# A change to a kernel

A Trainium2 kernel in Tile. Each change is traced through the code before it is run; then its result is given, and at the end why.

## The inputs

From the reference program:

~~~python
D_MODEL = 1024
BATCH = 1
SEQ = 512
DEPTH = 2
A_HEADS = 4
A_HEAD_DIM = 128
D_A = A_HEADS * A_HEAD_DIM
CHUNK = 128
B_GROUPS = 4
D_B = D_MODEL - D_A
B_CONV = 3
D_IN_AB = 2 * D_A + 3 * D_B
D_RNN = D_MODEL
LRU_HEADS = 8
LRU_HEAD_DIM = D_RNN // LRU_HEADS
C_CONV = 4
LRU_C = 8.0
N_GROUPS = 4
EXPERTS_PER_GROUP = 8
N_EXPERTS = N_GROUPS * EXPERTS_PER_GROUP
TOP_K = 2
D_EXPERT = 512
MOE_BLOCK = 128
N_EVEN = (DEPTH + 1) // 2
N_ODD = DEPTH // 2
EPS = 1e-6
kernel_name = "hybrid_gmlp_shortconv_rglru_hmoe"
_drawn_inputs = setup_inputs
def setup_inputs(seed: int = 0) -> dict:
    key = jax.random.key(seed)
    ks = jax.random.split(key, 26)
    def nrm(k, shape, scale):
        return jax.random.normal(k, shape, jnp.float32) * scale
    a8 = jax.random.uniform(ks[17], (N_ODD, D_RNN), jnp.float32, 0.9, 0.999)
    a_base = a8 ** (1.0 / LRU_C)
    c_lambda = jnp.log(a_base) - jnp.log1p(-a_base)
    return {
        "x": nrm(ks[0], (BATCH, SEQ, D_MODEL), 1.0),
        "norm_mix_g": 1.0 + nrm(ks[1], (DEPTH, D_MODEL), 0.05),
        "norm_ffn_g": 1.0 + nrm(ks[2], (DEPTH, D_MODEL), 0.05),
        "norm_final_g": 1.0 + nrm(ks[3], (D_MODEL,), 0.05),
        "ab_w_in": nrm(ks[4], (N_EVEN, D_MODEL, D_IN_AB), D_MODEL ** -0.5),
        "a_ln_g": 1.0 + nrm(ks[5], (N_EVEN, D_A), 0.05),
        "a_ws": nrm(ks[6], (N_EVEN, A_HEADS, CHUNK, CHUNK), CHUNK ** -0.5),
        "a_ws_b": 1.0 + nrm(ks[7], (N_EVEN, A_HEADS, CHUNK), 0.1),
        "b_conv_w": nrm(ks[8], (N_EVEN, B_CONV, D_B), B_CONV ** -0.5),
        "ab_w_out": nrm(ks[9], (N_EVEN, D_A + D_B, D_MODEL), (D_A + D_B) ** -0.5),
        "c_w_in": nrm(ks[10], (N_ODD, D_MODEL, 2 * D_RNN), D_MODEL ** -0.5),
        "c_conv_w": nrm(ks[11], (N_ODD, C_CONV, D_RNN), C_CONV ** -0.5),
        "c_conv_b": nrm(ks[12], (N_ODD, D_RNN), 0.01),
        "c_w_a": nrm(ks[13], (N_ODD, LRU_HEADS, LRU_HEAD_DIM, LRU_HEAD_DIM), LRU_HEAD_DIM ** -0.5),
        "c_b_a": nrm(ks[14], (N_ODD, D_RNN), 0.01),
        "c_w_x": nrm(ks[15], (N_ODD, LRU_HEADS, LRU_HEAD_DIM, LRU_HEAD_DIM), LRU_HEAD_DIM ** -0.5),
        "c_b_x": nrm(ks[16], (N_ODD, D_RNN), 0.01),
        "c_lambda": c_lambda,
        "c_w_out": nrm(ks[18], (N_ODD, D_RNN, D_MODEL), D_RNN ** -0.5),
        "moe_w_rg": nrm(ks[19], (DEPTH, D_MODEL, N_GROUPS), D_MODEL ** -0.5),
        "moe_b_rg": nrm(ks[20], (DEPTH, N_GROUPS), 0.01),
        "moe_w_re": nrm(ks[21], (DEPTH, D_MODEL, N_EXPERTS), D_MODEL ** -0.5),
        "moe_b_re": nrm(ks[22], (DEPTH, N_EXPERTS), 0.01),
        "moe_w_gate": nrm(ks[23], (DEPTH, N_EXPERTS, D_MODEL, D_EXPERT), D_MODEL ** -0.5),
        "moe_w_up": nrm(ks[24], (DEPTH, N_EXPERTS, D_MODEL, D_EXPERT), D_MODEL ** -0.5),
        "moe_w_down": nrm(ks[25], (DEPTH, N_EXPERTS, D_EXPERT, D_MODEL), D_EXPERT ** -0.5),
    }
def setup_inputs(seed=0):
    import zlib
    import numpy as np
    out = dict(_drawn_inputs(seed))
    spreads = {}
    factors = {'c_b_a': 31.624, 'c_b_x': 8.0, 'moe_b_rg': 6.356, 'moe_b_re': 3.293}
    for name, (base, spread) in spreads.items():
        noise = np.random.default_rng([zlib.crc32(name.encode()), seed]).standard_normal(out[name].shape)
        drawn = base * np.exp(spread * noise) if base else spread * noise
        out[name] = __import__('jax').numpy.asarray(drawn.astype(out[name].dtype))
    for name, factor in factors.items():
        out[name] = (out[name] * factor).astype(out[name].dtype)
    return out
~~~

## The kernel

This version passes the check below. Parts that the changes do not touch are left out, as marked.

~~~python
from collections import deque
from contextlib import ExitStack
import concourse.bass as bass
import concourse.tile as tile
from concourse import mybir
from concourse._compat import with_exitstack
F32 = mybir.dt.float32
F32R = mybir.dt.float32r
BF = mybir.dt.bfloat16
I32 = mybir.dt.int32
U32 = mybir.dt.uint32
AF = mybir.ActivationFunctionType
OP = mybir.AluOpType
AX = mybir.AxisListType
ENG = mybir.EngineType
P = 128
T = 512
NT = 4
D = 1024
NJ = 8
NE = 32
CAP = 64
NPAIR = NE // 2
NQ = NPAIR // 2
NOV = 16
NPT = NPAIR + NOV // 2
EPS = 1e-6
RING = 9
AHEAD = 5
BIG = 1.0e6
LOW = -3.0e38
@with_exitstack
def hybrid_trunk(ctx: ExitStack, tc: tile.TileContext, x, norm_mix_g, norm_ffn_g, norm_final_g,
# ... lines 34 to 38 left out
    V, A, G, TE, SY = nc.vector, nc.scalar, nc.gpsimd, nc.tensor, nc.sync
    cons = ctx.enter_context(tc.tile_pool(name="cons", bufs=1))
    ringp = ctx.enter_context(tc.tile_pool(name="ring", bufs=RING))
    big = ctx.enter_context(tc.tile_pool(name="big", bufs=1))
    ps = ctx.enter_context(tc.tile_pool(name="ps", bufs=1, space=bass.MemoryType.PSUM))
    ctx.enter_context(tc.manual_schedule())
    def bank(i, name, shape=(P, 512), dtype=F32):
        return ps.tile(list(shape), dtype, tag=f"b{i}", name=name)
    def f(ap):
        return ap.bitcast(F32)
    stream = []
    def units(kind, u, src, slot="w"):
        n = src.shape[1] * src.shape[2] // 2048
        k = src.shape[1] // n
        for i in range(n):
            stream.append((kind, u, src[:, i * k:(i + 1) * k, :], slot))
    def moe_stream(l):
        slots = ["D1"] + ["w"] * RING + ["D0"]
        n = 0
        for i in range(NPAIR):
            for w, k in ((moe_w_gate, NJ), (moe_w_up, NJ), (moe_w_down, 4)):
                for s in range(2):
                    for e in (2 * i, 2 * i + 1):
                        units("moe", e, w[l, e].rearrange("(p j) f -> p j f", j=k)[:, s * k // 2:(s + 1) * k // 2, :],
                              slots[n % len(slots)])
                        n += 1
    Y0 = (4, 5, 6, 7, 0, 1, 2, 3)
    Y1 = tuple(range(NJ))
    def blocks_of(w):
        return w.rearrange("(j p) f -> p j f", p=P)
# ... lines 69 to 75 left out
    for u in (2, 3, 0, 1):
        units("wi1", u, c_w3[:, :, u * 512:(u + 1) * 512])
        if u == 2:
            stream.append(("wax", 0, [w[0].rearrange("h i j -> i h j") for w in (c_w_a, c_w_x)], "C1"))
    for u in range(2):
        units("wo1", u, c_o3[:, :, u * 512:(u + 1) * 512])
    moe_stream(1)
    ring, aside = deque(), deque()
# ... lines 84 to 86 left out
    def prefetch():
        while pos[0] < stop_at[0] and free[stream[pos[0]][3]]:
            _, _, src, slot = stream[pos[0]]
            pos[0] += 1
            free[slot] -= 1
            pool = ringp if slot == "w" else big
            if isinstance(src, list):
                t = pool.tile([P, len(src), src[0].shape[1], src[0].shape[2]], F32, tag=slot, name="w")
                for i, part in enumerate(src):
                    SY.dma_start(t[:, i], part)
            else:
                t = pool.tile([P, src.shape[1], src.shape[2]], F32, tag=slot, name="w")
                SY.dma_start(t, src)
            if slot == "C1":
                aside.append(t)
            else:
                ring.append((t, slot))
    def take(kind, u):
        while stream[pos[1]][3] == "C1":
            pos[1] += 1
        k, v, _, _ = stream[pos[1]]
        assert (k, v) == (kind, u), (k, v, kind, u)
        pos[1] += 1
        t, slot = ring.popleft()
        used.append(slot)
        return t
    used = deque()
    def done(n=1):
        for _ in range(n):
            free[used.popleft()] += 1
        prefetch()
    bg = deque()
    def later(fn, cost=0.6, must=True):
        bg.append((fn, cost, must))
    def pump(budget):
        while bg and budget > 0:
            fn, cost, _ = bg.popleft()
            fn()
            budget -= cost
    def flush():
        while any(must for _, _, must in bg):
            bg.popleft()[0]()
    def buf(k, shape, name, dtype=F32):
        return big.tile([P, *shape], dtype, tag=f"q{k}", name=name)
    rows0 = cons.tile([NJ, P], F32, name="rows0")
    SY.dma_start(rows0, norm_mix_g[0].rearrange("(m p) -> m p", p=P))
    xin = [big.tile([P, 2, D], F32, tag=f"C{i}", name="xin") for i in range(2)]
# ... lines 134 to 136 left out
    rows = cons.tile([P, P], F32, name="rows")
# ... lines 138 to 149 left out
    ji = big.tile([P, P], I32, tag="t21", name="ji")
    G.iota(ji, pattern=[[1, P]], base=0, channel_multiplier=-1)
    iota = cons.tile([P, 256], F32, name="iota")
    G.iota(iota, pattern=[[1, 256]], base=0, channel_multiplier=0, allow_small_or_imprecise_dtypes=True)
    pidx = cons.tile([P, NPT], F32, name="pidx")
    G.iota(pidx, pattern=[[P, NPT]], base=0, channel_multiplier=1, allow_small_or_imprecise_dtypes=True)
    prow = cons.tile([P, NPT + 1], F32, name="prow")
    G.iota(prow, pattern=[[P, NPT + 1]], base=0, channel_multiplier=0, allow_small_or_imprecise_dtypes=True)
    ident = cons.tile([P, P], F32, name="ident")
    V.tensor_scalar(ident, ji, 0.0, None, op0=OP.is_equal)
    one = cons.tile([P, 1], F32, name="one")
    V.memset(one, 1.0)
    dummy = cons.tile([P, 1], F32, name="dummy")
    def warm(func):
        A.activation(dummy, one, func)
    warm(AF.Sqrt)
    gcol = cons.tile([P, 2, NJ], F32, name="gcol")
    ws = big.tile([P, NT, P], F32, tag="t20", name="ws")
    wr = cons.tile([P, 2, NJ, 36], F32, name="wr")
    upper = cons.tile([P, P], BF, name="upper")
    ones = cons.tile([P, P], BF, name="ones")
    e64 = cons.tile([P, NE], BF, name="e64")
    lim = cons.tile([P, NE], F32, name="lim")
    rank4 = cons.tile([P, 4], F32, name="rank4")
    cols = cons.tile([P, P], F32, name="cols")
    bw = big.tile([P, NT, P], F32, tag="sm1", name="bw")
    wst = big.tile([P, NT, P], F32, tag="sm2", name="wst")
    lc = cons.tile([P, 2, 8], F32, name="lc")
    half = cons.tile([P, 16], F32, name="half")
# ... lines 179 to 190 left out
    def late_constants():
        G.affine_select(ws, ws, pattern=[[0, NT], [-1, P]], compare_op=OP.is_ge, fill=0.0, base=0,
                        channel_multiplier=1)
        V.tensor_scalar(upper, ji, 0.0, None, op0=OP.is_gt)
        V.memset(ones, 1.0)
        V.tensor_scalar(e64, iota[:, 0:NE], float(CAP), ident[:, 0:1], op0=OP.mult, op1=OP.mult)
        V.tensor_scalar(lim, iota[:, 0:NE], float(CAP), float(CAP), op0=OP.mult, op1=OP.add)
        V.tensor_scalar(rank4, iota[:, 0:4], -1.0, 4.0, op0=OP.mult, op1=OP.add)
# ... lines 199 to 214 left out
    def lambda_constants(part):
        if part == 0:
            lam["q"] = big.tile([P, 6, 8], F32, tag="lam", name="q")
        ab, ex, w, w2, acc, lo = (lam["q"][:, k] for k in range(6))
        v = cols[:, 72:80]
        if part == 0:
            V.tensor_scalar(ab, v, -1.0, None, op0=OP.mult)
            V.tensor_tensor(ab, ab, v, op=OP.min)
            A.activation(ex, ab, AF.Exp)
            warm(AF.Silu)
            V.tensor_scalar(half, cols[:, 56:72], 0.5, None, op0=OP.mult)
        elif part == 1:
# ... lines 227 to 233 left out
        else:
            for k in (9, 7, 5, 3):
                V.scalar_tensor_tensor(acc, acc, 1.0 / k, w2, op0=OP.add, op1=OP.mult)
            V.scalar_tensor_tensor(acc, acc, 1.0, w, op0=OP.add, op1=OP.mult)
            V.tensor_scalar(lo, v, 0.0, -2.0, op0=OP.min, op1=OP.mult)
            V.scalar_tensor_tensor(lc[:, 0], acc, 4.0, lo, op0=OP.mult, op1=OP.add)
            V.tensor_scalar(lc[:, 1], lc[:, 0], -2.0, None, op0=OP.mult)
    xT = big.tile([P, NJ, T], F32, tag="xres", name="xT")
    def gain_row(r, b0, tag):
        g = big.tile([P, D], F32, tag=tag, name="gain")
        for s in range(2):
            pg = bank(b0 + s, f"pg{s}")
            for i in range(4):
                TE.matmul(pg[:, i * P:(i + 1) * P],
                          ident[:, r + 4 * s + i:r + 4 * s + i + 1].to_broadcast([P, P]), rows,
                          start=True, stop=True)
            A.copy(g[:, s * 512:(s + 1) * 512], pg)
        return g
    def rstd_of(ss, n=NT):
        ms = big.tile([P, 3, n], F32, tag="ms", name="ms", bufs=4)
        V.tensor_scalar(ms[:, 0], ss, 1.0 / D, EPS, op0=OP.mult, op1=OP.add)
        return rsqrt(ms)
    def rsqrt(ms):
        y, t = ms[:, 2], ms[:, 1]
        A.activation(t, ms[:, 0], AF.Sqrt)
        V.reciprocal(y, t)
        V.tensor_tensor(t, y, y, op=OP.mult)
        V.scalar_tensor_tensor(t, t, -0.5, ms[:, 0], op0=OP.mult, op1=OP.mult)
        V.scalar_tensor_tensor(y, t, 1.5, y, op0=OP.add, op1=OP.mult)
        return y
    def square_sums(o, sq, first, last):
        for c in range(NT):
            TE.matmul(o[:, c:c + 1], sq[:, c * P:(c + 1) * P], one, start=first and c == 0,
                      stop=last and c == NT - 1)
    class Normed:
        def __init__(self, rstd, gains, b):
            self.hh = big.tile([P, NJ, T], F32R, tag="A", name="hh")
            self.hl = big.tile([P, NJ, T], F32R, tag="B", name="hl")
            self.gains = gains
            self.row = bank(b, "prow")
            for c in range(NT):
                TE.transpose(self.row[:, c * P:(c + 1) * P], rstd[:, c:c + 1].to_broadcast([P, P]), ident)
            self.h = {}
        def make(self, j):
            if j < NJ:
                h = self.h[j] = buf(j % 2, (T,), "h")
                V.scalar_tensor_tensor(h, xT[:, j, :], self.gains[:, j:j + 1], self.row, op0=OP.mult, op1=OP.mult)
                A.copy(self.hh[:, j, :], h)
            if j:
                V.tensor_tensor(self.hl[:, j - 1, :], self.h[j - 1], f(self.hh)[:, j - 1, :], op=OP.subtract)
        def begin(self):
            self.make(0)
            self.make(1)
            for j in range(2, NJ + 1):
                later(lambda j=j: self.make(j), 1.9)
    def transposed_input():
        pt = bank(0, "pg0", (P, NJ))
        TE.transpose(pt, rows0, ident[0:NJ, 0:NJ])
        gains = cons.tile([P, NJ], F32, name="gains0")
        V.tensor_copy(gains, pt)
        ss = big.tile([P, NT], F32, tag="ss", name="ss")
        for c in range(NT):
            xc = xin[c // 2][:, c % 2, :]
            for s in range(2):
                pt = bank(1 + (2 * c + s) % 4, "pxt", (P, 4, P))
                for i in range(4):
                    TE.transpose(pt[:, i, :], xc[:, (4 * s + i) * P:(4 * s + i + 1) * P], ident)
                V.tensor_copy(xT[:, 4 * s:4 * s + 4, c * P:(c + 1) * P], pt)
            junk = big.tile([P, D], F32, tag="JK"[c % 2], name="junk")
            A.activation(junk, xc, AF.Square, accum_out=ss[:, c:c + 1])
        return Normed(rstd_of(ss), gains, 5)
    par = [0]
    def split(w, lo):
        par[0] += 1
        shape = [P, *w.shape[1:]]
        wh = big.tile(shape, F32R, tag=f"w{par[0] % 2}", name="wh")
        wl = big.tile(shape, F32R, tag=f"w{par[0] % 2 + 2}", name="wl")
        A.copy(wh, w)
        lo.tensor_tensor(wl, w, f(wh), op=OP.subtract)
        return wh, wl
    first = {}
    def ahead(kind, u, lo=V):
        w = take(kind, u)
        first[kind, u] = w, split(w[:, 0, :], lo)
    def unit(kind, u, b0, step, budget=1.9, begin=lambda: None, lo=V, then=lambda: None):
        o = [bank(b0 + m, f"pu{m}") for m in range(4)]
        if (kind, u) not in first:
            ahead(kind, u, lo)
        w, nxt = first.pop((kind, u))
        begin()
        for j in range(NJ):
            wh, wl = nxt
            if j + 1 < NJ:
                if j % 4 == 3:
                    w = take(kind, u)
                nxt = split(w[:, (j + 1) % 4, :], lo)
            else:
                then()
            if j % 4 == 3:
                done()
            step(o, wh, wl, j, j == 0, j == NJ - 1)
            pump(budget)
        flush()
        return o
    def first_out(kind):
        w = take(kind, 0)
        first[kind, 0] = w, split(w[:, :, 0:P], V)
    def columns_of(n):
        def step(o, wh, wl, j, first, last):
            for i, (a, b) in enumerate(((wh, n.hh), (wh, n.hl), (wl, n.hh))):
                for m in range(4):
                    TE.matmul(o[m], a[:, m * P:(m + 1) * P], b[:, j, :], start=first and i == 0, stop=last and i == 2)
        return step
    def rows_of(n):
        def step(o, wh, wl, j, first, last):
            for i, (a, b) in enumerate(((n.hh, wh), (n.hl, wh), (n.hh, wl))):
                for c in range(NT):
                    TE.matmul(o[c], a[:, j, c * P:(c + 1) * P], b, start=first and i == 0, stop=last and i == 2)
        return step
    class Y:
        def __init__(self):
            self.parts = {}
        def part(self, tag, n, i):
            if tag not in self.parts:
                self.parts[tag] = big.tile([P, n, T], F32R, tag=tag, name="y")
            return self.parts[tag][:, i, :]
        def hi(self, j):
            return self.part(f"C{j // 4}", 4, j % 4)
        def lo(self, j):
            return self.part("D0", 4, j) if j < 4 else self.part("JK"[j // 2 - 2], 2, j % 2)
        def put(self, j, y, lo=V):
            A.copy(self.hi(j), y)
            lo.tensor_tensor(self.lo(j), y, f(self.hi(j)), op=OP.subtract)
    def mixer0():
        n = transposed_input()
        y = Y()
        step = columns_of(n)
        o = unit("wi0", 3, 0, step, 2.0, n.begin, then=lambda: ahead("wi0", 4))
        late_constants()
        gc = [buf(m, (T,), "gc") for m in range(4)]
        z = [buf(4 + m, (T + 2,), "z") for m in range(4)]
        for m in range(4):
            V.memset(z[m][:, 0:2], 0.0)
        for m in range(4):
            later(lambda m=m, o=o: A.copy(gc[m], o[m]), 0.3)
        later(columns, 0.6)
        later(lambda: warm(AF.Gelu_apprx_tanh), 0.1)
        o = unit("wi0", 4, 4, step, then=lambda: ahead("wi0", 1))
        def conv(m, k):
            if k == 0:
                V.tensor_scalar(gc[m], z[m][:, 0:T], cols[:, m:m + 1], None, op0=OP.mult)
            else:
                V.scalar_tensor_tensor(gc[m], z[m][:, k:k + T], cols[:, 4 * k + m:4 * k + m + 1], gc[m],
                                       op0=OP.mult, op1=OP.add)
        for m in range(4):
            later(lambda m=m, o=o: V.tensor_tensor(z[m][:, 2:], o[m], gc[m], op=OP.mult))
        for m in range(4):
            for k in range(3):
                later(lambda m=m, k=k: conv(m, k))
        o = unit("wi0", 1, 0, rows_of(n), 2.4, then=lambda: ahead("wi0", 2))
        vn = [buf(4 + c, (T,), "vn") for c in range(NT)]
        st = big.tile([P, NT, 6], F32, tag="st", name="st")
        mv = big.tile([P, NT, 2], F32, tag="mv", name="mv")
        ms = big.tile([P, 3, NT], F32, tag="ms0", name="ms")
        def vstat(c, o=o):
            A.activation(vn[c], o[c], AF.Gelu_apprx_tanh)
            V.bn_stats(st[:, c, :], vn[c])
            V.bn_aggr(mv[:, c, :], st[:, c, :])
        def vnorm():
            V.tensor_scalar(ms[:, 0], mv[:, :, 1], 1.0, EPS, op0=OP.mult, op1=OP.add)
            r = rsqrt(ms)
            for c in range(NT):
                V.tensor_scalar(vn[c], vn[c], mv[:, c, 0:1], r[:, c:c + 1], op0=OP.subtract, op1=OP.mult)
            warm(AF.Gelu_apprx_tanh)
        for c in range(NT):
            later(lambda c=c: vstat(c), 0.7)
        later(vnorm, 1.9)
        o = unit("wi0", 2, 4, step, then=lambda: ahead("wi0", 0))
        mixed = [buf(4 + m, (T,), "mixed") if m < 0 else None for m in range(4)]
        mx = {}
        def gate_b(m, o=o):
            V.tensor_tensor(gc[m], o[m], gc[m], op=OP.mult)
        def mix(m):
            mx[m] = bank(4 + m, f"mx{m}")
            for c in range(NT):
                TE.matmul(mx[m][:, c * P:(c + 1) * P], vn[c][:, m * P:(m + 1) * P], wst[:, m, :],
                          start=True, stop=True)
        def bias(m):
            mixed[m] = buf(4 + m, (T,), "mixed")
            V.scalar_tensor_tensor(mixed[m].rearrange("p (c t) -> p c t", c=NT),
                                   mx[m].rearrange("p (c t) -> p c t", c=NT), cols[:, 12 + m:13 + m],
                                   bw[:, m:m + 1, :].to_broadcast([P, NT, P]), op0=OP.mult, op1=OP.add)
        for m in range(4):
            later(lambda m=m: gate_b(m))
        for m in range(4):
            later(lambda m=m: mix(m), 0.1)
        for m in range(4):
            later(lambda m=m: bias(m))
        for m in range(4):
            later(lambda m=m: y.put(4 + m, gc[m]))
        o = unit("wi0", 0, 0, step, then=lambda: first_out("wo0"))
        def gated(m, o=o):
            if m < 4:
                ug = buf(2 + m % 2, (T,), "ug")
                A.activation(ug, o[m], AF.Gelu_apprx_tanh)
                V.tensor_tensor(mixed[m], mixed[m], ug, op=OP.mult)
            if m:
                y.put(m - 1, mixed[m - 1])
        for m in range(5):
            later(lambda m=m: gated(m), 1.2)
        return y
    def mixer1(rstd):
        n = Normed(rstd, cols[:, 88:96], 4)
        y = Y()
        step = columns_of(n)
        tags = ("t20", "t21", "sm1", "sm2")
        wax = []
        def recurrence(h0, o):
            hs = range(h0, h0 + 4)
            if h0:
                d1 = big.tile([P, 4, T], F32, tag="D1", name="xc")
                xc = {h: d1[:, h - h0, :] for h in hs}
            else:
                jk = [big.tile([P, 2, T], F32, tag=t, name="xc") for t in "JK"]
                xc = {h: jk[h // 2][:, h % 2, :] for h in hs}
            tr, ti, tt = {}, {}, {}
            def conv(h):
                m = h - h0
                A.activation(xc[h], o[m], AF.Identity, scale=cols[:, 40 + h:41 + h], bias=cols[:, 48 + h:49 + h])
                for k in (2, 1, 0):
                    d = 3 - k
                    V.scalar_tensor_tensor(xc[h][:, d:], o[m][:, :T - d], cols[:, 16 + 8 * k + h:17 + 8 * k + h],
                                           xc[h][:, d:], op0=OP.mult, op1=OP.add)
            def gates(h):
                if not wax:
                    wax.append(aside.popleft())
                for g, th in enumerate((tr, ti)):
                    pg = bank(h0 + (h - h0) // 2 * 2 + g, "pgate")
                    TE.matmul(pg, wax[0][:, g, h, :], xc[h], start=True, stop=True)
                    th[h] = buf(2 * (h - h0) + g, (T,), "th")
                    A.activation(th[h], pg, AF.Tanh, scale=0.5, bias=half[:, 8 * g + h:8 * g + h + 1])
            def decay(h):
                tt[h] = big.tile([P, T], F32, tag=tags[h - h0], name="tt")
                A.activation(tt[h], tr[h], AF.Tanh, scale=lc[:, 0, h:h + 1], bias=lc[:, 0, h:h + 1])
                A.activation(tr[h], tr[h], AF.Exp, scale=lc[:, 1, h:h + 1], bias=lc[:, 1, h:h + 1])
                q = tr[h]
                V.tensor_scalar(q, q, 0.5, 0.5, op0=OP.mult, op1=OP.add)
                V.scalar_tensor_tensor(ti[h], ti[h], 1.0, xc[h], op0=OP.add, op1=OP.mult)
                V.scalar_tensor_tensor(xc[h], tt[h], 1.0, q, op0=OP.add, op1=OP.mult)
                V.scalar_tensor_tensor(q, xc[h], 2.0, q, op0=OP.subtract, op1=OP.mult)
                V.tensor_tensor(ti[h], ti[h], q, op=OP.mult)
                V.tensor_scalar(q, q, -2.0, -1.0, op0=OP.mult, op1=OP.add)
            def roots():
                for h in hs:
                    A.activation(tt[h], tt[h], AF.Sqrt)
                warm(AF.Gelu_apprx_tanh if h0 else AF.Exp)
            def scan(h):
                V.scalar_tensor_tensor(ti[h], ti[h], -1.0, tt[h], op0=OP.mult, op1=OP.mult)
                V.tensor_tensor_scan(xc[h], tr[h], ti[h], 0.0, op0=OP.mult, op1=OP.add)
            return conv, gates, decay, roots, scan, xc
        ug = {}
        def gated(h, o, hs):
            if h in hs:
                ug[h] = buf(2 + h % 2, (T,), "ug")
                A.activation(ug[h], o[h % 4], AF.Gelu_apprx_tanh)
                V.tensor_tensor(ug[h], ug[h], hs[h], op=OP.mult)
            if h - 1 in hs:
                y.put(h - 1, ug[h - 1])
        def queue(*slots):
            for slot in slots:
                for i, t in enumerate(slot):
                    later(lambda t=t: t[0](*t[1:]), 1 if i + 1 == len(slot) else 0)
        o = unit("wi1", 2, 0, step, 2.0, n.begin, then=lambda: ahead("wi1", 3, G))
        c, g, d, roots, s, hs0 = recurrence(0, o)
        queue([(warm, AF.Exp), (c, 0)], [(c, 1)], [(g, 0), (c, 2)], [(g, 1), (d, 0)], [(c, 3)], [(g, 2), (d, 1)],
              [(g, 3), (d, 2)], [(d, 3)])
        o = unit("wi1", 3, 4, step, 1, lo=G, then=lambda: ahead("wi1", 0, G))
        roots0, s0 = roots, s
        c, g, d, roots, s, hs1 = recurrence(4, o)
        queue([(c, 4)], [(c, 5)], [(c, 6), (roots0,)], [(c, 7), (s0, 0)], [(g, 4), (s0, 1)], [(g, 5), (s0, 2)], [(g, 6), (s0, 3)], [(g, 7), (d, 4)])
        o = unit("wi1", 0, 0, step, 1, lo=G, then=lambda: ahead("wi1", 1, G))
        queue([(d, 5)], [(d, 6)], [(d, 7)], [], [(roots,)], [(s, 4), (s, 5)], [(s, 6), (s, 7)])
        queue(*[[(gated, m, o, hs0)] for m in range(5)])
        o = unit("wi1", 1, 4, step, 2, lo=G, then=lambda: first_out("wo1"))
        def freed():
            free["D1"] = 1
            prefetch()
        for m in range(4, 9):
            later(lambda m=m, o=o: gated(m, o, hs1), 1.2)
        later(freed, 0)
        return y
    def project(kind, y, js, b0, moe):
        order = [(0, 0), (1, 0), (0, 1), (1, 1)] + [(m, kh) for m in range(2, NJ) for kh in range(2)]
        ws, o = {}, {}
        def piece(n):
            if n == len(order):
                return None
            m, kh = order[n]
            u = m // 4
            if n == 0:
                w, two = first.pop((kind, 0))
                ws[0] = [w, take(kind, 0)]
                return two
            if u not in ws:
                ws[u] = [take(kind, u) for _ in range(2)]
            w = split(ws[u][kh][:, :, m % 4 * P:(m % 4 + 1) * P], V)
            if (m % 4, kh) == (3, 1):
                done(2)
            return w
        nxt = piece(0)
        for n, (m, kh) in enumerate(order):
            wh, wl = nxt
            nxt = piece(n + 1)
            if not kh:
                o[m] = bank(b0 + m % 2, "po")
            for i, (w, part) in enumerate(((wh, y.hi), (wh, y.lo), (wl, y.hi))):
                for kk in range(4):
                    TE.matmul(o[m], w[:, kk, :], part(js[4 * kh + kk]), start=kh + i + kk == 0,
                              stop=(kh, i, kk) == (1, 2, 3))
                if moe and (m, kh, i) == (NJ - 1, 1, 0):
                    moe.sums()
            if n == 0:
                pump(3.5)
            if n == 1:
                pump(1e9)
                if moe:
                    warm(AF.Sqrt)
            if kh:
                V.tensor_tensor(xT[:, m, :], o[m], xT[:, m, :], op=OP.add)
                if m == 0:
                    continue
            if moe and (m > 1 and not kh or (m, kh) == (1, 1)):
                moe.block(m - 1)
        if moe:
            moe.block(NJ - 1)
    class Moe:
        def __init__(self, l, b0):
            self.l = l
            self.b0 = b0
            s1 = big.tile([P, 512], F32, tag="sm1", name="s1")
            self.s2 = big.tile([P, 512], F32, tag="sm2", name="s2")
            self.rt = [big.tile([P, 512], F32, tag=f"t2{k}", name="rt") for k in range(2)]
            self.used = [0, 0]
            self.e12 = s1[:, 0:256].rearrange("p (k c e) -> p k c e", k=2, c=NT)
            self.own = s1[:, 256:384].rearrange("p (c e) -> p c e", c=NT)
            self.eb = big.tile([P, NT, NE], BF, tag="eb", name="eb")
            self.brow = self.sm(36)
            misc = bank(b0 + 2, "misc", (P, 512))
            pb = misc[:, 400:436]
            TE.matmul(pb, ident[:, 124 + l:125 + l].to_broadcast([P, P]), rows[:, 0:36], start=True, stop=True)
            V.tensor_copy(self.brow, pb)
            self.pl = misc[:, 0:144].rearrange("p (c e) -> p c e", c=NT)
            self.ss = misc[:, 144:148]
            self.pr = bank((b0 + 6) % 8, "prank", (P, NT + 1, NE))
            self.sq = None
            self.xh = self.xl = None
            self.st = {}
            self.xt = {}
        def sm(self, *shape):
            n = 1
            for d in shape:
                n *= d
            k = 0 if self.used[0] + n <= 512 else 1
            t = self.rt[k][:, self.used[k]:self.used[k] + n]
            self.used[k] += n
            assert self.used[k] <= 512
            if len(shape) == 1:
                return t
            names = "abcd"[:len(shape)]
            return t.rearrange(f"p ({' '.join(names)}) -> p {' '.join(names)}",
                               **{k: d for k, d in zip(names, shape)})
        def block(self, m):
            sq = buf(m % 2, (T,), "sq")
            A.activation(sq, xT[:, m, :], AF.Square)
            for c in range(NT):
                TE.matmul(self.pl[:, c, :], xT[:, m, c * P:(c + 1) * P], wr[:, self.l, m, :],
                          start=(m == 0 and c == 0), stop=False)
            if m == 0:
                self.acc = big.tile([P, T], F32, tag="t1b", name="acc")
                self.sq = sq
                self.xh = big.tile([P, NT, NJ, P], F32R, tag="A", name="xh")
                self.xl = big.tile([P, NT, NJ, P], F32R, tag="B", name="xl")
            elif m < NJ - 1:
                G.tensor_tensor(self.acc, self.sq if m == 1 else self.acc, sq, op=OP.add)
            else:
                square_sums(self.ss, sq, False, True)
            pt = bank(self.b0 + 3, "ptr")
            for c in range(NT):
                TE.transpose(pt[:, c * P:(c + 1) * P], xT[:, m, c * P:(c + 1) * P], ident)
            def rows_of_block(t):
                return t[:, :, :, 16 * m:16 * m + 16].rearrange("t c j q -> t c q j")
            pt4 = pt.rearrange("t (c q j) -> t c q j", c=NT, j=NJ)
            def parts():
                A.copy(rows_of_block(self.xh), pt4)
                V.tensor_tensor(rows_of_block(self.xl), pt4, rows_of_block(f(self.xh)), op=OP.subtract)
            if m < NJ - 1:
                parts()
            else:
                self.last_parts = parts
        def sums(self):
            square_sums(self.ss, self.acc, False, False)
        def choose(self):
            sm = self.sm
            lg, gm = sm(NT, 36), sm(NT)
            self.rstd = rstd_of(self.ss)
            V.tensor_tensor(lg, self.pl, self.rstd.unsqueeze(2).to_broadcast([P, NT, 36]), op=OP.mult)
            V.tensor_tensor(lg, lg, self.brow[:, None, :].to_broadcast([P, NT, 36]), op=OP.add)
            l3 = lg[:, :, 32:36]
            V.tensor_reduce(gm, l3, op=OP.max, axis=AX.X)
            eq, mx = sm(NT, 4), sm(NT)
            V.tensor_tensor(eq, l3, gm.unsqueeze(2).to_broadcast([P, NT, 4]), op=OP.is_equal)
            V.tensor_tensor(eq, eq, rank4[:, None, :].to_broadcast([P, NT, 4]), op=OP.mult)
            V.tensor_reduce(mx, eq, op=OP.max, axis=AX.X)
            V.tensor_tensor(eq, eq, mx.unsqueeze(2).to_broadcast([P, NT, 4]), op=OP.is_lt)
            for c in range(NT):
                V.scalar_tensor_tensor(self.own[:, c].rearrange("p (g e) -> p g e", g=4),
                                       eq[:, c].unsqueeze(2).to_broadcast([P, 4, 8]), LOW,
                                       lg[:, c, 0:32].rearrange("p (g e) -> p g e", g=4), op0=OP.mult, op1=OP.add)
            v8 = sm(NT, 8)
            ix = big.tile([P, NT, 8], U32, tag="ix", name="ix")
            for c in range(NT):
                V.max(v8[:, c], self.own[:, c])
            for c in range(NT):
                V.max_index(ix[:, c], v8[:, c], self.own[:, c])
            for k in range(2):
                V.tensor_tensor(self.e12[:, k], iota[:, None, 0:NE].to_broadcast([P, NT, NE]),
                                ix[:, :, k:k + 1].to_broadcast([P, NT, NE]), op=OP.is_equal)
            V.tensor_tensor(self.eb, self.e12[:, 0], self.e12[:, 1], op=OP.add)
            for c in range(NT):
                pr = self.pr[:, c, :]
                TE.matmul(pr, ones, e64, start=True, stop=False)
                for cc in range(c):
                    TE.matmul(pr, ones, self.eb[:, cc, :], start=False, stop=False)
                TE.matmul(pr, upper, self.eb[:, c, :], start=False, stop=True)
            self.last_parts()
            top = sm(2, NT)
            for k in range(2):
                V.tensor_scalar(top[:, k], ix[:, :, k], float(CAP), float(CAP), op0=OP.mult, op1=OP.add)
            pk = self.s2[:, 0:256].rearrange("p (k c e) -> p k c e", k=2, c=NT)
            for k in range(2):
                V.tensor_tensor(pk[:, k], self.e12[:, k], self.pr[:, 0:NT], op=OP.mult)
            self.slot, self.over = sm(2, NT), sm(2, NT)
            sl = sm(2, NT)
            V.tensor_reduce(sl, pk, op=OP.add, axis=AX.X)
            V.tensor_tensor(self.over, sl, top, op=OP.is_ge)
            V.scalar_tensor_tensor(self.slot, self.over, BIG, sl, op0=OP.mult, op1=OP.add)
            self.lg, self.gm, self.v8 = lg, gm, v8
        def spread(self, q, c):
            if c == 0:
                self.st[q] = []
                self.at = self.slot
                if q:
                    self.at = big.tile([P, 2, NT], F32, tag="sq", name="at", bufs=2)
                    V.tensor_scalar(self.at, self.slot, -256.0 * q, None, op0=OP.add)
            if c % 2 == 0:
                self.st[q].append(buf(2 * (q % 2) + c // 2, (2, 256), "st", F32R))
            st = self.st[q][c // 2][:, c % 2]
            tmp = big.tile([P, 256], F32, tag="t1a", name="tmp", bufs=2)
            if c == NT - 1 and q == 0:
                tm2 = big.tile([P, 256], F32, tag="t1b", name="tm2")
                G.tensor_scalar(tmp, iota[:, 0:256], self.at[:, 0, c:c + 1], None, op0=OP.is_equal)
                G.tensor_scalar(tm2, iota[:, 0:256], self.at[:, 1, c:c + 1], None, op0=OP.is_equal)
                G.tensor_tensor(st, tmp, tm2, op=OP.add)
            else:
                V.tensor_scalar(tmp, iota[:, 0:256], self.at[:, 0, c:c + 1], None, op0=OP.is_equal)
                V.scalar_tensor_tensor(st, iota[:, 0:256], self.at[:, 1, c:c + 1], tmp, op0=OP.is_equal, op1=OP.add)
        def gather(self, q, j, n=256, st=None):
            if j == 0:
                self.xt[q] = big.tile([P, NJ, n], F32, tag=f"C{q % 2}" if q < NQ else "J", name="xt")
            st = st or (lambda c: self.st[q][c // 2][:, c % 2])
            px = bank((5, 4)[j % 2] if q == 0 else 5, "px", (P, n))
            for c in range(NT):
                TE.matmul(px, self.xh[:, c, j, :], st(c), start=(c == 0), stop=False)
                TE.matmul(px, self.xl[:, c, j, :], st(c), start=False, stop=(c == NT - 1))
            g = gcol[:, self.l, j:j + 1]
            if j % 2 or q == 0:
                A.activation(self.xt[q][:, j, :], px, AF.Copy, scale=g)
            else:
                V.tensor_scalar(self.xt[q][:, j, :], px, g, None, op0=OP.mult)
        def gates(self):
            sm, pr, l3 = self.sm, self.pr, self.lg[:, :, 32:36]
            for cc in range(NT):
                TE.matmul(pr[:, NT, :], ones, self.eb[:, cc, :], start=(cc == 0), stop=(cc == NT - 1))
            ex, d21 = sm(NT, 4), sm(NT)
            V.tensor_tensor(ex, l3, self.gm.unsqueeze(2).to_broadcast([P, NT, 4]), op=OP.subtract)
            V.tensor_tensor(d21, self.v8[:, :, 1], self.v8[:, :, 0], op=OP.subtract)
            A.activation(ex, ex, AF.Exp)
            A.activation(d21, d21, AF.Exp)
            warm(AF.Silu)
            cnt, nb, ends, adj, one32 = sm(NE), sm(NE), sm(NE), sm(NE), sm(NE)
            V.tensor_copy(cnt, pr[:, NT, :])
# ... lines 725 to 757 left out
            self.gp = big.tile([P, 2, 2 * NT, NPT], F32, tag="t1b", name="gp")
# ... lines 759 to 761 left out
            self.po = big.tile([P, 2 * NT, P], F32, tag="J", name="po")
# ... lines 763 to 765 left out
        def extras(self):
            sm, ends = self.sm, self.ends
            self.obf = big.tile([P, NOV], F32, tag="obf", name="obf")
# ... lines 769 to 779 left out
            self.cnt_i = big.tile([1, 1], I32, tag="cnt_i", name="cnt_i")
            V.tensor_copy(self.cnt_i, nit[0:1, 0:1])
        def by_slot(self):
            pgs = bank(6, "pgs", (P, 2, NPT))
            for i in range(2 * NT):
                TE.matmul(pgs, self.po[:, i], self.gp[:, :, i, :], start=(i == 0), stop=(i == 2 * NT - 1))
            self.gs = big.tile([P, 2, NPT], F32, tag="gs", name="gs")
            V.tensor_copy(self.gs, pgs)
        def slot_rows(self):
            self.sr = big.tile([P, 2, T], F32, tag="K", name="sr")
            for k in range(2):
                pb = bank(6 + k, f"psr{k}")
                for c in range(NT):
                    TE.transpose(pb[:, c * P:(c + 1) * P], self.slots[:, k, c:c + 1].to_broadcast([P, P]), ident)
                A.copy(self.sr[:, k], pb)
        def place(self, col):
            sp = big.tile([P, T], F32R, tag="w0", name="sp")
            tmp = big.tile([P, T], F32, tag="t1b", name="tmp")
            V.tensor_scalar(tmp, self.sr[:, 0], col, None, op0=OP.is_equal)
            V.scalar_tensor_tensor(sp, self.sr[:, 1], col, tmp, op0=OP.is_equal, op1=OP.add)
            return sp
        def combine(self, sp, yh, yl, after=None):
            def step(i):
                pc = bank(6 + i % 2, f"pc{i % 2}")
                if self.l:
# ... lines 805 to 813 left out
                if after:
                    after(i, self)
            return [lambda i=i: step(i) for i in range(NJ)]
        def token_rows(self):
            self.rows = big.tile([P, NT, D], F32, tag="xres", name="rows1")
            for c in range(NT):
                G.tensor_tensor(self.rows[:, c, :].rearrange("t (p j) -> t j p", j=NJ), f(self.xh)[:, c],
                                f(self.xl)[:, c], op=OP.add)
        def two(self, o, xt, w, j, first, last, wide):
            for s in range(2):
                TE.matmul(o[64 * s:64 * s + 64, :], xt[:, 64 * s:64 * s + 64], w[s][:, j, wide],
                          start=first, stop=last)
        def experts(self, xt, by, weights, done, between, during=lambda k, j: None, n=4):
            pg, pu = bank(0, "pg"), bank(1, "pu")
            for k, o in enumerate((pg, pu)):
# ... lines 829 to 835 left out
                if k == 0:
                    between(0)
                    sg = big.tile([P, 512], F32, tag="w1", name="sg")
                    A.activation(sg, pg, AF.Silu, scale=by(1))
            hid = big.tile([P, 512], F32, tag="w2", name="hid")
# ... lines 841 to 845 left out
            hT = big.tile([P, 4, P], F32, tag="w3", name="hT")
# ... lines 847 to 859 left out
            between(3)
            yh = [buf(4 + s, (512,), "yh", F32R) for s in range(2)]
            yl = [buf(6 + s, (512,), "yl", F32R) for s in range(2)]
            for s in range(2):
                A.activation(yh[s], pd[s], AF.Copy, scale=by(0))
                V.scalar_tensor_tensor(yl[s], pd[s], by(0), f(yh[s]), op0=OP.mult, op1=OP.subtract)
            return yh, yl
        def blocks(self, after):
# ... lines 868 to 874 left out
                def during(k, j):
                    if p == 0 and k == 0:
                        for i in ((0, 1) if j == 0 else (j + 1,) if j < NJ - 1 else ()):
                            self.gather(0, i)
                    if steps and 8 * k + j >= 2 and j % 2 == 0:
                        steps.pop(0)()
# ... lines 881 to 922 left out
            prefetch()
            warm(AF.Sqrt)
            for t in steps:
                t()
        def overflow(self, n_over):
            slot = big.tile([P, 2, NT], F32, tag="sq", name="slot", bufs=2)
            by = big.tile([P, 2, NOV // 2], F32, tag="go", name="by")
            col = big.tile([P, 1], F32, tag="ocol", name="col")
# ... lines 931 to 933 left out
            nxt = big.tile([P, NOV], F32, tag="nxt", name="nxt")
            eid = big.tile([1, 2], I32, tag="eid", name="eid")
            with tc.For_i(0, n_over, 1):
                V.tensor_copy(eid, self.obf[0:1, 0:2])
                ids = [nc.values_load(eid[0:1, s:s + 1], engines=[ENG.SP], min_val=0, max_val=NE - 1,
                                      skip_runtime_bounds_check_because="a count of 32 comparisons, at most 31")
                       for s in range(2)]
                so = [buf(i, (2, P), "so", F32R) for i in range(2)]
                for c in range(NT):
                    tmp = big.tile([P, P], F32, tag="t1a", name="tmp", bufs=2)
# ... lines 944 to 948 left out
                def loaded(k, part):
                    src, n = ((moe_w_gate, NJ), (moe_w_up, NJ), (moe_w_down, 4))[k]
                    j, h = (part, 0) if k < 2 else divmod(part, 2)
                    w = []
                    for s in range(2):
                        w.append(big.tile([P, 1, 512], F32, tag=f"sm{s + 1}", name="wo"))
                        e = src[self.l][bass.ds(ids[s], 1)].rearrange("o (p j) f -> p (o j) f", j=n)
                        SY.dma_start(w[s], e[:, j:j + 1, 512 * h:512 * h + 512])
                    return w
# ... lines 958 to 966 left out
    def moe_after(kind, y, js, l, b0, after, stop_here):
        if stop_here:
            return project(kind, y, js, b0, None)
        m = Moe(l, b0)
        warm(AF.Sqrt)
        project(kind, y, js, b0, m)
        free["D0"] = free["D1"] = 1
        prefetch()
        m.choose()
        warm(AF.Exp)
        for c in range(NT):
            m.spread(0, c)
        m.gates()
        if l:
            m.token_rows()
        m.blocks(after)
        return m
    def store():
        o = out[0].rearrange("(c p) d -> p c d", p=P)
        for j in range(NJ):
            pt = bank(j % 8, "pst", (P, NT, P))
            for c in range(NT):
                TE.transpose(pt[:, c, :], xT[:, j, c * P:(c + 1) * P], ident)
            r = buf(j, (NT, P), "r")
            V.tensor_copy(r, pt)
            SY.dma_start(o[:, :, j * P:(j + 1) * P], r)
    class Sums:
        def __init__(self, b):
            self.o = bank(b, "pss", (P, NT))
            self.sq = {}
        def __call__(self, i):
            self.sq[i] = buf(i % 4, (T,), "sq")
            A.activation(self.sq[i], xT[:, i, :], AF.Square)
            if i in (1, 3, 5):
                G.tensor_tensor(self.sq[i], self.sq[i], self.sq[i - 1], op=OP.add)
            if i in (3, 5):
                square_sums(self.o, self.sq[i - 2], i == 3, False)
            if i == 7:
                for k in (5, 6, 7):
                    square_sums(self.o, self.sq[k], False, k == 7)
    y = mixer0()
    late = []
    def sums(i, m):
        if not late:
            late.append(Sums(5))
        late[0](i)
# ... lines 1013 to 1016 left out
    if stop == "m1":
        moe_after("wo1", y, Y1, 1, 0, None, True)
        return store()
    o = out[0].rearrange("(c p) d -> p c d", p=P)
    fin = {}
    def finish(i, m):
        c, s = divmod(i, 2)
        if not fin:
            fin["ss"] = big.tile([P, NT, 2], F32, tag="ss", name="ss")
        ss = fin["ss"]
        h = slice(s * 512, (s + 1) * 512)
        A.activation(buf(s, (T,), "junk"), m.rows[:, c, h], AF.Square, accum_out=ss[:, c, s:s + 1])
        for k in {3: [0], 5: [1], 7: [2, 3]}.get(i, []):
            ms = big.tile([P, 3, 1], F32, tag="ms", name="ms", bufs=4)
# ... lines 1031 to 1033 left out
            r = big.tile([P, D], F32, tag=("A", "B", "D0", "D1")[k], name="r")
# ... lines 1035 to 1039 left out
            SY.dma_start(o[:, k, :], r)
    m = moe_after("wo1", y, Y1, 1, 0, finish if stop is None else None, False)
    if stop == "e1":
        for c in range(NT):
            SY.dma_start(o[:, c, :], m.rows[:, c, :])
_INS = ['x', 'norm_mix_g', 'norm_ffn_g', 'norm_final_g',
# ... lines 1046 to 1048 left out
_OUTS = [((1, 512, 1024), 'float32')]
def kernel(**inputs):
# ... lines 1051 to 1057 left out
    for name in _INS:
        a = _np.ascontiguousarray(inputs[name])
        arrays[f"in_{name}_dram"] = a
        args.append(nc.dram_tensor(f"in_{name}_dram", a.shape, _mybir.dt.from_np(a.dtype), kind="ExternalInput").ap())
    for i, (shape, dtype) in enumerate(_OUTS):
        dt = _mybir.dt.from_np(_np.dtype(dtype))
        args.append(nc.dram_tensor(f"out_{i}_dram", shape, dt, kind="ExternalOutput").ap())
# ... lines 1065 to 1070 left out
~~~

## The check

Each version is built for the chip and then run in the instruction-level simulator with its race detector on. The run must end, and the outputs must be finite and agree with the reference within bounds. A version can fail by a data race, a semaphore race, a deadlock, NaN or inf, wrong values, a read of memory that it has not written, or a refusal by the build. The simulator fills memory that was never written with NaN and refuses most reads of bytes that still belong to an earlier tile. Tile gives a tile its slot at its first write; tiles of one tag take their slots in the order in which the code first writes them, while other ready work may be reordered; a deadlock over slots is found when the kernel is built.

## Change 1, to the kernel above

~~~diff
--- before.py
+++ after.py
@@ -480,6 +480,8 @@
                 V.tensor_scalar(q, q, 0.5, 0.5, op0=OP.mult, op1=OP.add)
                 V.scalar_tensor_tensor(ti[h], ti[h], 1.0, xc[h], op0=OP.add, op1=OP.mult)
                 V.scalar_tensor_tensor(xc[h], tt[h], 1.0, q, op0=OP.add, op1=OP.mult)
+            def newton(h):
+                q = tr[h]
                 V.scalar_tensor_tensor(q, xc[h], 2.0, q, op0=OP.subtract, op1=OP.mult)
                 V.tensor_tensor(ti[h], ti[h], q, op=OP.mult)
                 V.tensor_scalar(q, q, -2.0, -1.0, op0=OP.mult, op1=OP.add)
@@ -490,31 +492,31 @@
             def scan(h):
                 V.scalar_tensor_tensor(ti[h], ti[h], -1.0, tt[h], op0=OP.mult, op1=OP.mult)
                 V.tensor_tensor_scan(xc[h], tr[h], ti[h], 0.0, op0=OP.mult, op1=OP.add)
-            return conv, gates, decay, roots, scan, xc
+            return conv, gates, decay, newton, roots, scan, xc
         ug = {}
-        def gated(h, o, hs):
+        def gated(h, o, hs, lo=V):
             if h in hs:
                 ug[h] = buf(2 + h % 2, (T,), "ug")
                 A.activation(ug[h], o[h % 4], AF.Gelu_apprx_tanh)
                 V.tensor_tensor(ug[h], ug[h], hs[h], op=OP.mult)
             if h - 1 in hs:
-                y.put(h - 1, ug[h - 1])
+                y.put(h - 1, ug[h - 1], lo)
         def queue(*slots):
             for slot in slots:
                 for i, t in enumerate(slot):
                     later(lambda t=t: t[0](*t[1:]), 1 if i + 1 == len(slot) else 0)
         o = unit("wi1", 2, 0, step, 2.0, n.begin, then=lambda: ahead("wi1", 3, G))
-        c, g, d, roots, s, hs0 = recurrence(0, o)
-        queue([(warm, AF.Exp), (c, 0)], [(c, 1)], [(g, 0), (c, 2)], [(g, 1), (d, 0)], [(c, 3)], [(g, 2), (d, 1)],
-              [(g, 3), (d, 2)], [(d, 3)])
+        c, g, d, w, roots, s, hs0 = recurrence(0, o)
+        queue([(warm, AF.Exp), (c, 0)], [(c, 1)], [(g, 0), (c, 2)], [(g, 1), (d, 0), (w, 0)], [(c, 3)], [(g, 2), (d, 1), (w, 1)],
+              [(g, 3), (d, 2), (w, 2)], [(d, 3), (w, 3)])
         o = unit("wi1", 3, 4, step, 1, lo=G, then=lambda: ahead("wi1", 0, G))
         roots0, s0 = roots, s
-        c, g, d, roots, s, hs1 = recurrence(4, o)
-        queue([(c, 4)], [(c, 5)], [(c, 6), (roots0,)], [(c, 7), (s0, 0)], [(g, 4), (s0, 1)], [(g, 5), (s0, 2)], [(g, 6), (s0, 3)], [(g, 7), (d, 4)])
+        c, g, d, w, roots, s, hs1 = recurrence(4, o)
+        queue([(c, 4)], [(c, 5)], [(c, 6), (roots0,)], [(c, 7), (s0, 0)], [(g, 4), (s0, 1)], [(g, 5), (s0, 2)], [(g, 6), (s0, 3), (d, 4)], [(g, 7), (d, 5)])
         o = unit("wi1", 0, 0, step, 1, lo=G, then=lambda: ahead("wi1", 1, G))
-        queue([(d, 5)], [(d, 6)], [(d, 7)], [], [(roots,)], [(s, 4), (s, 5)], [(s, 6), (s, 7)])
-        queue(*[[(gated, m, o, hs0)] for m in range(5)])
-        o = unit("wi1", 1, 4, step, 2, lo=G, then=lambda: first_out("wo1"))
+        e = lambda m, lo=V: (gated, m, o, hs0, lo)
+        queue([(d, 6)], [(d, 7)], [(roots,)], [e(0,G), (w, 4)], [e(1,G),(w, 5), (s, 4)], [e(2,G),(w, 6), (s, 5)], [e(3,G),(w, 7), (s, 6)], [e(4,G), (s, 7)])
+        o = unit("wi1", 1, 4, step, 1, lo=G, then=lambda: first_out("wo1"))
         def freed():
             free["D1"] = 1
             prefetch()
~~~

### Trace

1. Diff, in order.
 - `decay(h)` now ends after `xc[h] = (tt+1)*q`. A new `newton(h)` holds the last three Vector instructions, on `tr[h]`, `xc[h]` and `ti[h]`.
 - `recurrence` returns six items plus `newton`, seven names in all.
 - `gated` takes `lo=V` and hands it to `y.put`, so the low part can be subtracted on GpSimd into tag D0 (or J/K).
 - First queue (during `unit("wi1", 3, ...)`): `(w, h)` right after each `(d, h)`.
 - Second queue (during `unit("wi1", 0, ...)`): `(d, 4)` joins the `(g, 6)` slot and `(d, 5)` joins `(g, 7)`.
 - Third queue (during `unit("wi1", 1, ...)`): `gated` for heads 0..3 is interleaved with `newton` and `scan` of heads 4..7. Tags q0..q7 are involved. The budget drops from 2 to 1.

2. Unpacking. `return conv, gates, decay, newton, roots, scan, xc` gives seven values, and both call sites unpack seven: `c, g, d, w, roots, s, hs0` and `... hs1`. `newton` redefines `q = tr[h]`, which was local to `decay`. No name is missing. In `mixer1`, `w` is otherwise unused, because `unit` and `split` have their own.

3. Does `e = lambda m, lo=V: (gated, m, o, hs0, lo)` pick up the wrong `o`? The calls `e(0,G)` and the rest are evaluated while the argument lists of `queue` are built, before `o = unit("wi1", 1, ...)` rebinds the name. The tuples hold banks 0..3 of unit 0, as before. Closed.

4. First queue, heads 0..3. `(d, 0), (w, 0)` run the same instructions in the same order as the old `decay`. Head 3 is `[(d, 3), (w, 3)]`. Nothing moves relative to anything else.

5. Second queue. The slots are c4; c5; c6+roots0; c7+s0(0); g4+s0(1); g5+s0(2); g6+s0(3)+d4; g7+d5. `gates(4)` takes `buf(2*(h-h0)+g)` = q0, q1, whose former users `tr[0]`, `ti[0]` are last read in s0(0), one slot earlier. g5 takes q2, q3 after s0(1), g6 takes q4, q5 after s0(2), and g7 takes q6, q7 after s0(3). `decay(4)` takes tag t20 from `tt[0]`, last read in s0(0), and `decay(5)` takes t21 from `tt[1]`, last read in s0(1). Every former user ends earlier in the code.

6. PSUM in that queue. `bank(h0 + (h - h0)//2*2 + g)` gives banks 4, 5 for heads 4, 5 and banks 6, 7 for heads 6, 7. The convs c4..c7 that read `o[0..3]` in those banks come first. Unit 1 takes 4..7 after `flush()`. Closed.

7. Values with `newton` after `roots`. `roots` overwrites `tt[h]` with its square root. `newton` reads `xc[h]`, `tr[h]` and `ti[h]`, not `tt`; the one reader of the unrooted `tt`, `V.scalar_tensor_tensor(xc[h], tt[h], 1.0, q, ...)`, stayed in `decay`. d6 and d7 precede `(roots,)`. Each scan comes after its newton: w4 before s4, w5 before s5, w6 before s6, w7 before s7. The arithmetic is sound.

8. `y.put(..., lo=G)`: `lo.tensor_tensor(self.lo(j), y, f(self.hi(j)), op=OP.subtract)` has three SBUF operands. GpSimd is barred from PSUM, and `ug` is SBUF. Closed.

9. Which slots does the moved `gated` take? For head 0, `ug[h] = buf(2 + h % 2, (T,), "ug")` is tag q2, and for head 1 it is tag q3. The pool `big` has `bufs=1`, so each tag has one slot. From step 5, after g4..g7:
 - `tr[4]`=q0, `ti[4]`=q1
 - `tr[5]`=q2, `ti[5]`=q3
 - `tr[6]`=q4, `ti[6]`=q5
 - `tr[7]`=q6, `ti[7]`=q7

 So q2 and q3 belong to head 5. Are they finished when `gated(0)` is reached?

10. Third queue by hand. Cost is 1 at each slot's end and the budget is 1, so each pump runs one slot.
 - j=0: d6
 - j=1: d7
 - j=2: roots
 - j=3: gated(0), newton(4)
 - j=4: gated(1), newton(5), scan(4)
 - j=5: gated(2), newton(6), scan(5)

 At j=3 the first write of `ug[0]` is `A.activation(ug[h], o[h % 4], AF.Gelu_apprx_tanh)` into q2. `tr[5]` still has accesses at j=4 (`newton(5)`: `V.scalar_tensor_tensor(q, xc[h], 2.0, q, ...)`) and at j=5 (`scan(5)`: `V.tensor_tensor_scan(xc[h], tr[h], ti[h], ...)`). In the old queue all scans came before `gated(0)`, so q2 and q3 were free.

11. Following it. A tile's slot is released after all its accessors. `ug[0]`'s activation must wait for `scan(5)` on Vector. Straight after that activation Vector has `V.tensor_tensor(ug[h], ug[h], hs[h], ...)`, which needs it, and the kernel is under `tc.manual_schedule()`, so that multiply stands ahead of `newton(5)` and `scan(5)` on Vector. The Trainium skill's page on PSUM states that Vector's queue is strict FIFO. The activation waits for scan(5), scan(5) stands behind the multiply, and the multiply waits for the activation: a cycle.

12. Could reordering rescue it? Moving newton(5) and scan(5) ahead of the multiply on Vector would open this link, but the schedule is manual. Head 1 has the same shape: `ug[1]` wants q3 at j=4 while `ti[5]` is written by `newton(5)` and read by `scan(5)` after it.

13. Could it surface as stale data instead? The slot is granted only on release, so `ug[0]` does not overwrite a live `tr[5]`; the request is never met. The cycle lies in slot allocation, where the build looks. A report as a read of another tile's bytes is the lesser alternative.

14. Remaining places. `y.put(0..3)` writes `hi` in C0 and `lo` in D0, neither used by `xc` of heads 4..7, which sit in D1. `freed` still follows the last gated(8). Nothing else is found.

15. Weighing. The one fault is certain on every schedule that keeps the written order: `ug[0]` claims q2 at j=3 of unit ("wi1", 1) while head 5's decay tile is still needed by later Vector work behind `ug[0]`'s own multiply. The forecast is a deadlock over slots, found when the kernel is built.

Verdict before the run: it deadlocks (chance of passing: 3 in 100).

### Result

The version deadlocked.

~~~text
DeadlockException: Deadlock detected!
Tile w_5777 (needed by I-5778, InstDMACopy from kernel.py::99) is waiting for a slot of tag 'D1' of pool 'big' (bufs=1); all of that tag's slots are held by xc_5313.
Tile ug_5604 (needed by I-5605, InstActivation from kernel.py::500) is waiting for a slot of tag 'q2' of pool 'big' (bufs=1); all of that tag's slots are held by th_5449.
If the tiles on a line above must be live at the same time, raise bufs= for their tag or give some of them another tag.
  line 1067, in kernel: with _tile.TileContext(nc) as tc:
~~~

## Trying a fix

Steps 10 and 11 found this: `ug_5604` is `ug[0]` asking for `q2`, and `th_5449` is `tr[5]`. The `D1` line follows, since `xc_5313` still awaits later head work. Finishing head 5 before `gated(0)` releases `q2` and `q3` while keeping the interleaving.

~~~diff
--- before.py
+++ after.py
@@ -516,5 +516,5 @@
         o = unit("wi1", 0, 0, step, 1, lo=G, then=lambda: ahead("wi1", 1, G))
         e = lambda m, lo=V: (gated, m, o, hs0, lo)
-        queue([(d, 6)], [(d, 7)], [(roots,)], [e(0,G), (w, 4)], [e(1,G),(w, 5), (s, 4)], [e(2,G),(w, 6), (s, 5)], [e(3,G),(w, 7), (s, 6)], [e(4,G), (s, 7)])
+        queue([(d, 6)], [(d, 7)], [(roots,)], [(w, 5), (s, 5), e(0,G)], [e(1,G), (w, 4)], [e(2,G), (w, 6), (s, 4)], [e(3,G), (w, 7), (s, 6)], [e(4,G), (s, 7)])
         o = unit("wi1", 1, 4, step, 1, lo=G, then=lambda: first_out("wo1"))
         def freed():
~~~

`newton(5)` and `scan(5)` now precede both first writes of `q2` and `q3`, so neither waits on later Vector work. Each remaining newton follows `roots` and precedes its scan, and there are still eight queue slots for eight pumps. The later `ug` tiles follow the puts of heads 0 and 1. The remaining risk is a hidden fault in the earlier writes to `C0` or `D0`, which looks small. Chance of passing: 92 in 100.

The patched version passed the check.

The pass confirms that completing head 5 before `gated(0)` removes both slot waits, though the patched version was not run on a chip. The patch cures the fault and keeps the split, the interleaving and the GpSimd subtraction. It gives up the order in which `gated(0)` stands before head 5's newton and scan, and moves head 5 ahead of head 4. Another tag in `buf(2 + h % 2, (T,), "ug")`, with a matching order, was not tried.

## Why change 1 failed

Tile gives a tile its slot at its first write. With `bufs=1` on the pool `big` and no `bufs=` given for the tag itself, that write waits for every access to the tag's current tile, so none of those accesses may be queued behind, or depend on, work that waits for the next tile of that tag. In the kernel before the change, all scans of heads 4 to 7 stood before `gated(0)` in the third queue, which left `q2` and `q3` with no access still to come. The change wrote `gated(0)` ahead of `newton(5)` and `scan(5)`, and its multiply on Vector holds them back.

On a chip. The build stops while the instructions are being ordered, so no program exists and nothing reaches a chip.

The trace in hindsight. The forecast was right. Step 9 decided it by mapping q2 and q3 to head 5, and steps 10 and 11 ran the queue and closed the loop. Step 9's "each tag has one slot" is too wide, since tags such as `ms` and `t1a` are given their own `bufs=`, but it holds for q0 to q7, which `buf` allocates without one. The result settles step 13: the failure is a slot wait found while building, not stale data. Steps 11 and 12 took the written order from the name `manual_schedule()`, whose meaning is not printed; the message and the pass after a change of queue order alone both fit that reading. The q3 collision in step 12 was not run separately, and the same queue line in the patched version removes it too. The trace did not name the D1 wait; it went away with the same patch, which bears out that it was a consequence.

To carry over. When queued work is interleaved, list the tiles that hold a tag's slots at the point where a moved function first writes a new tile of that tag. If no slot is free there, check that no remaining read or write of the tile whose slot it needs is queued behind, or depends on, an instruction that waits on the new tile.
